# A change to a kernel

A Trainium2 kernel in raw Bass for eight cores. Each change is traced through the code before it is run; then its result is given, and at the end why.

## The inputs

From the reference program:

~~~python
D_MODEL = 2048
BATCH = 1
SEQ = 256
DEPTH = 1
CHUNK = 64
SSD_EXPAND = 2
SSD_D_INNER = SSD_EXPAND * D_MODEL
SSD_HEAD_DIM = 64
SSD_HEADS = SSD_D_INNER // SSD_HEAD_DIM
SSD_GROUPS = 8
SSD_HEADS_PER_GROUP = SSD_HEADS // SSD_GROUPS
SSD_STATE = 128
SSD_CONV = 4
SSD_CONV_DIM = SSD_D_INNER + 2 * SSD_GROUPS * SSD_STATE
SSD_NORM_GROUP = SSD_D_INNER // SSD_GROUPS
ATT_HEAD_DIM = 64
ATT_Q_HEADS = D_MODEL // ATT_HEAD_DIM
ATT_KV_HEADS = 8
ATT_GROUP = ATT_Q_HEADS // ATT_KV_HEADS
ATT_Q_WIDTH = ATT_Q_HEADS * ATT_HEAD_DIM
ATT_KV_WIDTH = ATT_KV_HEADS * ATT_HEAD_DIM
ATT_WINDOW = 128
WINDOW_CHUNKS = ATT_WINDOW // CHUNK
ATT_SCALE = ATT_HEAD_DIM ** -0.5
FFN_HIDDEN = -(-8 * D_MODEL // (3 * 256)) * 256
DEEPNORM_ALPHA = (2 * DEPTH) ** 0.25
DEEPNORM_BETA = (8 * DEPTH) ** -0.25
LN_EPS = 1e-5
RMS_EPS = 1e-5
IN_WIDTHS = (SSD_D_INNER, SSD_CONV_DIM, SSD_HEADS, ATT_Q_WIDTH, ATT_KV_WIDTH, ATT_KV_WIDTH, D_MODEL, D_MODEL)
N_IN = int(sum(IN_WIDTHS))
def setup_inputs(seed: int = 0) -> dict:
    key = jax.random.key(seed)
    ks = jax.random.split(key, 24)
    def nrm(k, shape, scale):
        return jax.random.normal(k, shape, F32) * scale
    x = jax.random.normal(ks[0], (BATCH, SEQ, D_MODEL), F32)
    w_in = nrm(ks[1], (DEPTH, D_MODEL, N_IN), D_MODEL ** -0.5)
    conv_w = nrm(ks[2], (DEPTH, SSD_CONV, SSD_CONV_DIM), SSD_CONV ** -0.5)
    conv_b = nrm(ks[3], (DEPTH, SSD_CONV_DIM), 0.02)
    dt0 = jnp.exp(jax.random.uniform(ks[4], (DEPTH, SSD_HEADS), F32, math.log(1e-3), math.log(1e-1)))
    dt_bias = dt0 + jnp.log(-jnp.expm1(-dt0))
    a_log = jnp.log(jax.random.uniform(ks[5], (DEPTH, SSD_HEADS), F32, 1.0, 16.0))
    d_skip = 1.0 + nrm(ks[6], (DEPTH, SSD_HEADS), 0.02)
    ssd_norm_w = 1.0 + nrm(ks[7], (DEPTH, SSD_D_INNER), 0.02)
    sinks = nrm(ks[8], (DEPTH, ATT_Q_HEADS), 1.0)
    w_pa = nrm(ks[9], (DEPTH, SSD_D_INNER, D_MODEL), SSD_D_INNER ** -0.5)
    w_pb = nrm(ks[10], (DEPTH, ATT_Q_WIDTH, D_MODEL), ATT_Q_WIDTH ** -0.5)
    w_o = nrm(ks[11], (DEPTH, D_MODEL, D_MODEL), DEEPNORM_BETA * D_MODEL ** -0.5)
    ln1_g = 1.0 + nrm(ks[12], (DEPTH, D_MODEL), 0.02)
    ln1_b = nrm(ks[13], (DEPTH, D_MODEL), 0.02)
    w_gu = nrm(ks[14], (DEPTH, D_MODEL, 2 * FFN_HIDDEN), D_MODEL ** -0.5)
    w_down = nrm(ks[15], (DEPTH, FFN_HIDDEN, D_MODEL), DEEPNORM_BETA * FFN_HIDDEN ** -0.5)
    ln2_g = 1.0 + nrm(ks[16], (DEPTH, D_MODEL), 0.02)
    ln2_b = nrm(ks[17], (DEPTH, D_MODEL), 0.02)
    return {"x": x, "w_in": w_in, "conv_w": conv_w, "conv_b": conv_b, "dt_bias": dt_bias,
            "a_log": a_log, "d_skip": d_skip, "ssd_norm_w": ssd_norm_w, "sinks": sinks,
            "w_pa": w_pa, "w_pb": w_pb, "w_o": w_o, "ln1_g": ln1_g, "ln1_b": ln1_b,
            "w_gu": w_gu, "w_down": w_down, "ln2_g": ln2_g, "ln2_b": ln2_b}
def setup_inputs(seed=0):
    import zlib
    import numpy as np
    out = dict(_drawn_inputs(seed))
    spreads = {}
    factors = {'conv_b': 7.481,
     'd_skip': 8.0,
     'ssd_norm_w': 8.0,
     'sinks': 56.905,
     'ln1_g': 2.783,
     'ln1_b': 2.667,
     'ln2_g': 8.444,
     'ln2_b': 8.216,
     'w_pb': 2.898}
    for name, (base, spread) in spreads.items():
        noise = np.random.default_rng([zlib.crc32(name.encode()), seed]).standard_normal(out[name].shape)
        drawn = base * np.exp(spread * noise) if base else spread * noise
        out[name] = __import__('jax').numpy.asarray(drawn.astype(out[name].dtype))
    for name, factor in factors.items():
        out[name] = (out[name] * factor).astype(out[name].dtype)
    return out
~~~

## The kernel

This version passes the check below. Parts that the changes do not touch are left out, as marked.

~~~python
from contextlib import ExitStack
import numpy as np
import concourse.bass as bass
from concourse import mybir
F32 = mybir.dt.float32
F32R = mybir.dt.float32r
ACT = mybir.ActivationFunctionType
ALU = mybir.AluOpType
AX = mybir.AxisListType
P = 128
CORES = 8
D_MODEL = 2048
SEQ = 256
OWN = SEQ // CORES
QUADS = P // OWN
QUAD_W = D_MODEL // QUADS
SSD_INNER = 2 * D_MODEL
SSD_HEADS = 64
SSD_GROUPS = 8
GROUP_HEADS = SSD_HEADS // SSD_GROUPS
SSD_STATE = 128
HEAD_DIM = 64
GROUP_W = SSD_INNER // SSD_GROUPS
CONV_TAPS = 4
CONV_DIM = SSD_INNER + 2 * SSD_GROUPS * SSD_STATE
Q_HEADS = 32
KV_HEADS = 8
KV_PAIRS = KV_HEADS // 2
ATT_CHUNK = 64
KEYS = 2 * ATT_CHUNK
KV_WIDTH = KV_HEADS * HEAD_DIM
FFN_HIDDEN = -(-8 * D_MODEL // (3 * 256)) * 256
HIDDEN_Q = FFN_HIDDEN // QUADS
HIDDEN_ROUNDS = [512, 512, HIDDEN_Q - 1024]
ALPHA = 2 ** 0.25
ATT_SCALE = HEAD_DIM ** -0.5
LN_EPS = 1e-5
RMS_EPS = 1e-5
Z_COL = 0
XS_COL = SSD_INNER
B_COL = XS_COL + SSD_INNER
C_COL = B_COL + SSD_GROUPS * SSD_STATE
DT_COL = Z_COL + SSD_INNER + CONV_DIM
Q_COL = DT_COL + SSD_HEADS
K_COL = Q_COL + Q_HEADS * HEAD_DIM
V_COL = K_COL + KV_WIDTH
GA_COL = V_COL + KV_WIDTH
GB_COL = GA_COL + D_MODEL
KT = D_MODEL // P
KT_H = FFN_HIDDEN // P
H_BLOCKS = HIDDEN_Q // P
CHUNK = 2048
RING = 10 * CHUNK
LOAD = 2 * CHUNK
LATE_RING, LATE_LOAD = 12 * CHUNK, 4 * CHUNK
LATE_TILE = 9
LANDINGS = 12
TAIL = 15
IN_FLIGHT = 2 * LOAD
TURNS = 3
FEATS = 6
HALF = CHUNK // 2
DT_HALF = (KT // 2 + 1) * SSD_HEADS
REACH = CONV_TAPS - 1
FIRST_LIGHTS = 6
LIGHTS_PER_GROUP = 12
W_Q, W_Z0, W_Z1, W_GA, W_GB, W_PB, W_PA, W_O, W_GU, W_DOWN = 0, 1, 2, 3, 4, 5, 6, 7, 8, 14
WIDE_TILES = [KT] * 6 + [2 * KT, KT] + [KT] * 6 + [KT_H + 1]
K_PAST, K_WIN, K_QSUM, K_SEL, K_KEYS = 0, 128, 256, 384, 512
K_TRI, K_CAUSAL, K_DIAG, K_VALID = 640, 672, 736, 768
K_WIDTH = 770
F_CONV = 0
F_BIAS = F_CONV + SSD_GROUPS * FEATS * CONV_TAPS
F_NORM = F_BIAS + SSD_GROUPS * FEATS
F_WIDTH = F_NORM + 2 * KT
PACK = K_WIDTH + F_WIDTH + KT * (REACH + OWN)
R_DT, R_ALOG, R_SKIP = KV_HEADS, KV_HEADS + SSD_HEADS, KV_HEADS + 2 * SSD_HEADS
R_SMALL = KV_HEADS + 3 * SSD_HEADS
def schedule():
    steps, count = [], {"chunk": 0, "turn": 0}
    def add(kind, *details, chunk=False, turns=0):
        c = t = None
        if chunk:
            c = count["chunk"]
            count["chunk"] += 1
        if turns:
            t = count["turn"]
            count["turn"] += turns
        steps.append((kind, c, t, details))
    wide = [(w, k) for w, n in enumerate(WIDE_TILES) for k in range(n)]
    at = [0]
    def lights(n):
        for w, k in wide[at[0]:at[0] + n]:
            add("wide", w, k, chunk=True)
        at[0] += n
# ... lines 96 to 144 left out
            lights(upto - LIGHTS_PER_GROUP * f // FEATS)
    rest = W_PA * KT + KT - at[0]
    for f in range(3):
        for kind, details, turns in extra[SSD_GROUPS, f]:
            add(kind, *details, turns=turns)
        lights(rest // 3 if f < 2 else rest - 2 * (rest // 3))
    lights(KT)
    add("merge", turns=1)
    add("ln_params", turns=4)
    lights(KT)
    add("norm", 0, turns=2)
    add("x1_turn", turns=1)
    for r in range(len(HIDDEN_ROUNDS)):
        lights(2 * KT)
        add("h_turn", r, turns=1)
    lights(KT_H + 1)
    add("norm", 1, turns=2)
    assert at[0] == len(wide)
    return steps
def chunk_cols(kind, details):
    if kind == "dt":
        return 2 * DT_HALF
    if kind == "wide":
        w, k = details
        if W_GU <= w < W_DOWN:
            return QUADS * HIDDEN_ROUNDS[(w - W_GU) // 2]
        if w == W_DOWN and k >= KT_H - 1:
            return HALF
    return CHUNK
def load_plan(chunk_steps):
    cols = [chunk_cols(kind, details) for kind, c, t, details in chunk_steps]
    total = len(cols)
    late, = (c for kind, c, t, details in chunk_steps if (kind,) + details == ("wide", W_PA, KT + LATE_TILE))
    lone = {total - 3, total - 2, total - 1}
    loads, held, chunk, at, begin = [], [], 0, 0, 0
    while chunk < total:
        ring, most = (LATE_RING, LATE_LOAD) if chunk >= late and chunk < total - TAIL else (LATE_RING if chunk >= late else RING, LOAD)
        if chunk == late:
            at = 0
            held.append((RING, LATE_RING, 1 + max(c for kind, c, t, details in chunk_steps if kind == "tall")))
        end = chunk + 1
        while (chunk not in lone and end < total and end not in lone and sum(cols[chunk:end + 1]) <= most):
            end += 1
        if chunk < late < end:
            end = late
        width = sum(cols[chunk:end])
        if at + width > ring:
            at = 0
        free = max([last for lo, hi, last in held if lo < at + width and hi > at], default=0)
        loads.append((chunk, end, at, width, free, begin))
        held.append((at, at + width, end))
        begin += P * width
        at += width
        chunk = end
    places = []
    for n, (first, end, at, width, free, begin) in enumerate(loads):
        assert n < LANDINGS or free >= loads[n - LANDINGS][1]
        for c in range(first, end):
            places.append((n, at + sum(cols[first:c]), cols[c]))
    return loads, places, places[late][0]
def hybrid_trunk(nc, a, out):
    steps = schedule()
    turn_of = {(kind,) + details: t for kind, c, t, details in steps if t is not None}
    chunk_steps = [s for s in steps if s[1] is not None]
    chunk_of = {(kind,) + details: c for kind, c, t, details in chunk_steps}
    loads, places, late_load = load_plan(chunk_steps)
    with ExitStack() as ctx:
        def sem(name):
            return ctx.enter_context(nc.semaphore(name))
        place = [(nc.sbuf_base + 63) // 64 * 64]
        def sbuf(name, *shape, dtype=F32, at=None):
            size = 4 * int(np.prod(shape))
            offset = place[0] if at is None else at[0]
            (place if at is None else at)[0] = offset + (size + 31) // 32 * 32
            assert offset + size <= nc.sbuf_usable_end, name
            return nc.alloc_sbuf_tensor_at(name + "_sb", [P, *shape], dtype, offset=offset)
# ... lines 221 to 233 left out
        cst, feat = pack[:, 0:K_WIDTH], pack[:, K_WIDTH:K_WIDTH + F_WIDTH]
# ... lines 235 to 237 left out
        after = sbuf("after", P)
        alpha_eye = sbuf("alpha_eye", P)
        rows = sbuf("rows", R_SMALL)
# ... lines 241 to 285 left out
        x1 = sbuf("x1", QUAD_W, at=mixer_only)
        x1_t = sbuf("x1_t", QUADS, P, at=mixer_only)
        gate_h = sbuf("gate_h", 512, at=mixer_only)
        hidden = sbuf("hidden", HIDDEN_Q, at=mixer_only)
        hidden_t = sbuf("hidden_t", H_BLOCKS, P, at=mixer_only)
        assert mixer_only[0] <= mixer_end
        quad_halves = sbuf("quad_halves", nc.vector.BN_STATS_DIM)
        quad_stat = sbuf("quad_stat", nc.vector.BN_AGGR_DIM)
        row_stat = sbuf("row_stat", 2)
        quad_dev = sbuf("quad_dev", 1)
        ln_rstd = sbuf("ln_rstd", 1)
        sqrt_warm = sbuf("sqrt_warm", 1)
        wide_ps = ctx.enter_context(nc.psum_tensor("wide_ps", [P, 2, 512], F32))
        tall_ps = ctx.enter_context(nc.psum_tensor("tall_ps", [P, 2, 512], F32))
        turn_ps = ctx.enter_context(nc.psum_tensor("turn_ps", [P, TURNS, 512], F32))
        y_ps = ctx.enter_context(nc.psum_tensor("y_ps", [P, 512], F32))[:]
        sinks = small[:, 0:KV_HEADS]
        dt_bias, a_log, d_skip = (small[:, o:o + SSD_HEADS] for o in (R_DT, R_ALOG, R_SKIP))
        rows_landed, consts_landed, params_landed = sem("rows_landed"), sem("consts_landed"), sem("params_landed")
# ... lines 305 to 309 left out
        chunk_used = sem("chunk_used")
        wide_taken = [sem(f"wide_taken{n}") for n in range(2)]
        kv_taken = sem("kv_taken")
        turn_done = sem("turn_done")
        turn_taken = [sem(f"turn_taken{n}") for n in range(TURNS)]
# ... lines 315 to 318 left out
        alog_exp, sp_arg, sp_exp, steps_ready = sem("alog_exp"), sem("sp_arg"), sem("sp_exp"), sem("steps_ready")
        own_terms_ready, seg_ready, decay_ready = sem("own_terms_ready"), sem("seg_ready"), sem("decay_ready")
        mix_ready, y_done, y_taken = sem("mix_ready"), sem("y_done"), sem("y_taken")
        y_var, y_sqrt, y_normed = sem("y_var"), sem("y_sqrt"), sem("y_normed")
        shifted, exp_done, prob_ready = sem("shifted"), sem("exp_done"), sem("prob_ready")
        merge_ready = sem("merge_ready")
        ln_quad, ln_dev, ln_sqrt = sem("ln_quad"), sem("ln_dev"), sem("ln_sqrt")
        warm_set = sem("warm_set")
        pool_step, consts_made = sem("pool_step"), sem("consts_made")
        ln_out = sem("ln_out")
        out_stored = sem("out_stored")
        dve_step = sem("dve_step")
        def wait_chunk(eng, c):
            eng.wait_ge(chunk_used, c + 1)
        def wait_landed(eng, n):
            eng.wait_ge(load_landed[n % LANDINGS], 16 * (n // LANDINGS + 1))
        def weights_of(c):
            n, at, width = places[c]
            return (ring if n < late_load else late_ring)[:, at:at + width]
        def wait_wide(eng, w):
            wait_chunk(eng, chunk_of["wide", w, WIDE_TILES[w] - 1])
        def wait_turn(eng, t):
            eng.wait_ge(turn_done, t + 1)
        def wait_turn_taken(eng, t):
            eng.wait_ge(turn_taken[t % TURNS], t // TURNS + 1)
        def wait_wide_taken(eng, w):
            eng.wait_ge(wide_taken[w % 2], w // 2 + 1)
        def turn(t):
            return turn_ps[:, t % TURNS, :]
        def wide(w):
            return wide_ps[:, w % 2, :]
        split_chunks = [s for s in chunk_steps if s[0] in ("dt", "kv") or s[0] == "tall" and s[3][1] != 1]
        split_index = {(kind,) + details: n for n, (kind, c, t, details) in enumerate(split_chunks)}
        def half_columns(kind, m):
            n = DT_HALF if kind == "dt" else HALF
            return slice(n * m, n * (m + 1))
        def wait_half_free(eng, index, m):
            if index and m == 0:
                eng.wait_ge(half_used, index)
            elif index:
                wait_chunk(eng, split_chunks[index - 1][1])
        def hidden_round(r):
            return sum(HIDDEN_ROUNDS[:r]), HIDDEN_ROUNDS[r]
        block = ctx.enter_context(nc.Block())
        @block.sync
        def _(sp_eng):
            sp_eng.dma_start(rows[0:QUADS], a["rows"]).then_inc(rows_landed, 16)
            sp_eng.dma_start(pack[:], a["pack"]).then_inc(consts_landed, 16)
            params = places[chunk_of["wide", W_PA, 0]][0]
            for n, (first, end, at, width, free, begin) in enumerate(loads):
                here = ring if n < late_load else late_ring
                if free:
                    sp_eng.wait_ge(chunk_used, free)
                if first >= len(places) - TAIL:
                    wait_landed(sp_eng, max(m for m in range(n - 1) if sum(loads[i][3] for i in range(m, n + 1)) > IN_FLIGHT))
                src = a["weights"][begin:begin + P * width].rearrange("(p c) -> p c", p=P)
                sp_eng.dma_start(here[:, at:at + width], src).then_inc(load_landed[n % LANDINGS], 16)
                if n == 0:
                    sp_eng.dma_start(x_raw[:].rearrange("p n k t -> p (n k t)"), a["x_win"]).then_inc(x_landed, 16)
                if n == params:
                    sp_eng.dma_start(ln_rows[0:QUADS], a["ln_rows"]).then_inc(params_landed, 16)
            for n in range(2):
                cols = slice(QUAD_W // 2 * n, QUAD_W // 2 * (n + 1))
                sp_eng.wait_ge(ln_out, 2 + n)
                sp_eng.dma_start(out[:, cols], res[:, cols]).then_inc(out_stored, 16)
            sp_eng.wait_ge(out_stored, 32)
        @block.gpsimd
        def _(pool):
            nc.gpsimd.memset(ones[:], 1.0).then_inc(pool_step, 1)
            nc.gpsimd.memset(alpha_eye[:], ALPHA).then_inc(pool_step, 1)
            nc.gpsimd.memset(kz[:], 0.0).then_inc(kz_zeroed, 1)
            nc.gpsimd.memset(sqrt_warm[:], 1.0).then_inc(warm_set, 1)
            pool.wait_ge(pool_step, 2)
            nc.gpsimd.affine_select(ident[:], ones[:], [[-1, P]], ALU.is_equal, 0.0, base=0, channel_multiplier=1
                                    ).then_inc(consts_made, 1)
            nc.gpsimd.affine_select(after[:], ones[:], [[-1, P]], ALU.is_gt, 0.0, base=0, channel_multiplier=1
                                    ).then_inc(consts_made, 1)
            nc.gpsimd.affine_select(alpha_eye[:], alpha_eye[:], [[-1, P]], ALU.is_equal, 0.0, base=0, channel_multiplier=1
                                    ).then_inc(consts_made, 1)
        @block.tensor
        def _(pe):
            def begin_turn(t):
                if t >= TURNS:
                    wait_turn_taken(pe, t - TURNS)
            def chunk_here(c):
                wait_landed(pe, places[c][0])
                return weights_of(c)
            def turn_tiles(t, tiles):
                begin_turn(t)
                for n, tile in enumerate(tiles):
                    mm = pe.transpose(turn(t)[:, P * n:P * n + P], tile, ident[:])
                mm.then_inc(turn_done, 1)
            def stationary(w, k):
                if w < W_PB:
                    return x_own[:, k, REACH:REACH + OWN]
                if w == W_PB:
                    src, n = yatt_t, k
                elif w == W_PA:
                    return y_t[:, k // KT, k % KT, :]
                else:
                    src, n = (merged_t if w == W_O else x1_t if w < W_DOWN else hidden_t), k
                return src[:, n // QUADS, OWN * (n % QUADS):OWN * (n % QUADS) + OWN]
            def wide_chunk(c, w, k):
                last = k == WIDE_TILES[w] - 1
                if k == 0 and w >= 2:
                    wait_wide_taken(pe, w - 2)
                if w == W_PB and k == 0:
                    for u in range(2):
                        wait_turn_taken(pe, turn_of["attend", u])
                if w == W_PA and k % KT == 0:
                    wait_turn_taken(pe, turn_of["y_turn", k // KT])
                if w == W_O and k == 0:
                    wait_turn_taken(pe, turn_of["merge",])
                if w == W_GU and k == 0:
                    wait_turn_taken(pe, turn_of["x1_turn",])
                if w == W_DOWN and k == 0:
                    for r in range(len(HIDDEN_ROUNDS)):
                        wait_turn_taken(pe, turn_of["h_turn", r])
                residual = w in (W_O, W_DOWN)
                if k == 0 and w == W_O:
                    for j in range(QUADS):
                        for b in range(QUADS):
                            pe.matmul(wide(w)[OWN * j:OWN * j + OWN, P * b:P * b + P], x_own[:, QUADS * j + b, REACH:REACH + OWN],
                                      alpha_eye[:], start=b == 0, stop=False, skip_group_check=True)
                elif k == 0 and w == W_DOWN:
                    for j in range(QUADS):
                        pe.matmul(wide(w)[OWN * j:OWN * j + OWN, :], alpha_eye[:, OWN * j:OWN * (j + 1)], x1[:],
                                  start=True, stop=False)
                n = HIDDEN_ROUNDS[(w - W_GU) // 2] if W_GU <= w < W_DOWN else QUAD_W
                first = 0
                if w == W_DOWN and k >= KT_H - 1:
                    n = QUAD_W // 2
                    first, k = n * (k - KT_H + 1), KT_H - 1
                weights = chunk_here(c)
                for j in range(QUADS):
                    mm = pe.matmul(wide(w)[OWN * j:OWN * j + OWN, first:first + n], stationary(w, k), weights[:, n * j:n * j + n],
                                   start=k == 0 and not residual, stop=last, skip_group_check=w == W_O)
                mm.then_inc(chunk_used, 1)
            def split_half(m, *chunk):
                done = 2 * split_index[chunk] + m + 1
                pe.wait_ge(hi_done, done)
                pe.wait_ge(lo_done, done)
                return w_hi[:, m, :], w_lo[:, m, :]
            def split_products(bank, step, *chunk):
                for m in range(2):
# ... lines 464 to 471 left out
                    if m == 0:
                        mm.then_inc(half_used, 1)
                mm.then_inc(chunk_used, 1)
            def tall_chunk(c, g, f):
                n = FEATS * g + f
                if n < 2:
                    pe.wait_ge(kv_taken, n + 1)
                else:
                    pe.wait_ge(proj_taken, n - 1)
                bank = tall_ps[:, n % 2, :]
                if f == 1:
                    weights = chunk_here(c)
                    for k in range(KT):
                        mm = pe.matmul(bank[:, 0:3 * (REACH + OWN)], weights[:, P * k:P * k + P],
                                       x_own[:, k:k + 1, :].to_broadcast([P, 3, REACH + OWN]),
                                       start=k == 0, stop=k == KT - 1)
                    mm.then_inc(chunk_used, 1)
                    return
                split_products(bank, P, "tall", g, f)
            pe.wait_ge(rows_landed, 16)
            pe.wait_ge(consts_landed, 16)
            for kind, c, t, details in steps:
# ... lines 494 to 513 left out
                elif kind == "kv":
                    for m in range(2):
# ... lines 516 to 523 left out
                        if m == 0:
                            mm.then_inc(half_used, 1)
                    mm.then_inc(chunk_used, 1)
                elif kind == "decay_sums":
                    pe.wait_ge(steps_ready, 1)
# ... lines 529 to 531 left out
                    pe.matmul(turn(t)[:, SSD_HEADS:2 * SSD_HEADS], cst[:, K_WIN:K_WIN + P], nda[:, 1, :], start=True, stop=True
                              ).then_inc(turn_done, 1)
                elif kind == "k_turn":
                    pe.wait_ge(kv_taken, 1)
                    turn_tiles(t, [k_tm[:, P * n:P * n + P] for n in range(KV_PAIRS)])
                elif kind == "tall":
                    tall_chunk(c, *details)
                elif kind == "wide":
                    wide_chunk(c, *details)
                elif kind == "decay":
                    pe.wait_ge(own_terms_ready, details[0] + 1)
                    begin_turn(t)
                    pe.matmul(turn(t)[:, 0:GROUP_HEADS * OWN], ones[:], own_terms[:].rearrange("p h l -> p (h l)"),
                              start=True, stop=True).then_inc(turn_done, 1)
                elif kind == "scores_cb":
                    g = details[0]
                    pe.wait_ge(conv_act, FEATS * g + 2)
                    begin_turn(t)
                    for m in range(2):
                        mm = pe.matmul(turn(t)[:, OWN * m:OWN * m + OWN], b_act[:, g % 2, P * m:P * m + P], c_act[:, g % 2, :],
                                       start=True, stop=True)
                    mm.then_inc(turn_done, 1)
                elif kind == "x_turn":
                    g, f = details
# ... lines 556 to 591 left out
                elif kind == "attend":
                    u = details[0]
                    wait_turn_taken(pe, turn_of["p_turn", u])
                    begin_turn(t)
                    for n in range(4):
                        pair = (4 * u + n) // 2
                        mm = pe.matmul(turn(t)[:, P * n:P * n + P], v_tm[:, P * pair:P * pair + P], prob_t[:, 4 * u + n, :],
                                       start=True, stop=True)
                    mm.then_inc(turn_done, 1)
                elif kind == "merge":
                    pe.wait_ge(merge_ready, 1)
                    turn_tiles(t, [merged[:, P * n:P * n + P] for n in range(QUADS)])
                elif kind == "norm":
                    n = details[0]
                    for u, (ready, stat) in enumerate(((ln_quad, quad_stat), (ln_dev, quad_dev))):
                        pe.wait_ge(ready, n + 1)
                        begin_turn(t + u)
                        pe.matmul(turn(t + u)[:, 0:2 - u], cst[:, K_QSUM:K_QSUM + P], stat[:], start=True, stop=True
                                  ).then_inc(turn_done, 1)
                elif kind == "x1_turn":
                    pe.wait_ge(ln_out, 1)
                    turn_tiles(t, [x1[:, P * n:P * n + P] for n in range(QUADS)])
                elif kind == "h_turn":
                    lo, size = hidden_round(details[0])
                    wait_wide_taken(pe, W_GU + 2 * details[0] + 1)
                    turn_tiles(t, [hidden[:, lo + P * n:lo + P * n + P] for n in range(size // P)])
        @block.scalar
        def _(act):
            A = nc.scalar.activation
            for kind, c, t, details in steps:
                if kind == "small":
                    wait_turn(act, t)
                    A(small[:], turn(t)[:, 0:R_SMALL], ACT.Copy).then_inc(turn_taken[t % TURNS], 1)
                    wait_turn_taken(act, t)
                    A(exp_alog[:], a_log, ACT.Exp).then_inc(alog_exp, 1)
                elif kind == "x_split":
# ... lines 628 to 630 left out
                elif kind in ("dt_split", "kv_split", "tall_split"):
                    chunk = (kind.removesuffix("_split"),) + details
                    weights, index = weights_of(chunk_of[chunk]), split_index[chunk]
                    wait_landed(act, places[chunk_of[chunk]][0])
                    if index == 0:
                        act.wait_ge(x_lo_done, 2)
# ... lines 637 to 695 left out
                elif kind == "p_turn":
                    u = details[0]
                    wait_turn(act, t)
                    A(prob_t[:, 4 * u:4 * u + 4, :].rearrange("p a t -> p (a t)"), turn(t), ACT.Copy
                      ).then_inc(turn_taken[t % TURNS], 1)
                elif kind == "attend":
                    u = details[0]
# ... lines 703 to 705 left out
                    A(yatt_t[HEAD_DIM:P, 2 * u:2 * u + 2, :], o[HEAD_DIM:P, 1], ACT.Copy
                      ).then_inc(turn_taken[t % TURNS], 1)
                elif kind in ("merge", "x1_turn"):
                    wait_turn(act, t)
                    dst = merged_t if kind == "merge" else x1_t
                    A(dst[:].rearrange("p a t -> p (a t)"), turn(t), ACT.Copy).then_inc(turn_taken[t % TURNS], 1)
                elif kind == "norm":
                    if details[0] == 0:
                        act.wait_ge(warm_set, 1)
                    A(sqrt_warm[:], sqrt_warm[:], ACT.Sqrt)
                    wait_turn_taken(act, t + 1)
                    A(ln_rstd[:], ln_rstd[:], ACT.Sqrt).then_inc(ln_sqrt, 1)
                elif kind == "h_turn":
                    lo, size = hidden_round(details[0])
                    wait_turn(act, t)
                    A(hidden_t[:, lo // P:(lo + size) // P, :].rearrange("p a t -> p (a t)"), turn(t)[:, 0:size], ACT.Copy
                      ).then_inc(turn_taken[t % TURNS], 1)
                elif kind == "wide" and details[1] == WIDE_TILES[details[0]] - 1:
                    w = details[0]
                    if w == W_Q:
                        wait_wide(act, w)
                        A(q_sb[:], wide(w), ACT.Copy, scale=ATT_SCALE).then_inc(wide_taken[w % 2], 1)
                    elif w in (W_Z0, W_Z1):
                        wait_wide(act, w)
                        A(z_act[:, w - W_Z0, :], wide(w), ACT.Silu).then_inc(wide_taken[w % 2], 1)
                    elif w in (W_GA, W_GB):
                        wait_wide(act, w)
                        A((gate_a if w == W_GA else gate_b)[:], wide(w), ACT.Sigmoid).then_inc(wide_taken[w % 2], 1)
                    elif W_GU <= w < W_DOWN and (w - W_GU) % 2 == 0:
                        wait_wide(act, w)
# ... lines 736 to 740 left out
        def _(dve):
            V = nc.vector
            stepped = [0]
            def link(ins):
                ins.then_inc(dve_step, 1)
                stepped[0] += 1
                dve.wait_ge(dve_step, stepped[0])
            def heads(v, g):
                return v[:, :, GROUP_HEADS * g:GROUP_HEADS * g + GROUP_HEADS].unsqueeze(3).to_broadcast([P, 2, GROUP_HEADS, OWN])
# ... lines 750 to 806 left out
            def shift_scores(u, t):
                half = slice(4 * u, 4 * u + 4)
                wait_turn(dve, t)
                keys = cst[:, K_KEYS:K_KEYS + KEYS].unsqueeze(1).to_broadcast([P, 4, KEYS])
                V.tensor_tensor(prob[:, half, :], turn(t).rearrange("p (a s) -> p a s", a=4), keys, ALU.add
                                ).then_inc(turn_taken[t % TURNS], 1)
                wait_turn_taken(dve, t)
                link(V.tensor_reduce(peak[:, half], prob[:, half, :], AX.X, ALU.max))
                link(V.tensor_tensor(peak[:, half], peak[:, half], sinks[:, half], ALU.max))
                link(V.tensor_tensor(sink_d[:, half], sinks[:, half], peak[:, half], ALU.subtract))
                V.tensor_tensor(prob[:, half, :], prob[:, half, :], peak[:, half].unsqueeze(2).to_broadcast([P, 4, KEYS]), ALU.subtract
                                ).then_inc(shifted, 1)
            def normalize(u):
                half = slice(4 * u, 4 * u + 4)
                dve.wait_ge(exp_done, u + 1)
                link(V.tensor_reduce(denom[:, half], prob[:, half, :], AX.X, ALU.add))
                link(V.tensor_tensor(denom[:, half], denom[:, half], sink_d[:, half], ALU.add))
                link(V.reciprocal(denom[:, half], denom[:, half]))
                V.tensor_tensor(prob[:, half, :], prob[:, half, :], denom[:, half].unsqueeze(2).to_broadcast([P, 4, KEYS]), ALU.mult
                                ).then_inc(prob_ready, 1)
            def layer_norm(n, t):
                w = W_O if n == 0 else W_DOWN
                wait_wide(dve, w)
                wait_turn_taken(dve, turn_of["ln_params",] + 3)
                link(V.bn_stats(quad_halves[:], wide(w)))
                V.bn_aggr(quad_stat[:], quad_halves[:]).then_inc(ln_quad, 1)
                wait_turn(dve, t)
                V.tensor_copy(row_stat[:], turn(t)[:, 0:2]).then_inc(turn_taken[t % TURNS], 1)
                wait_turn_taken(dve, t)
                link(V.tensor_tensor(quad_dev[:], quad_stat[:, 0:1], row_stat[:, 0:1], ALU.subtract))
                V.tensor_tensor(quad_dev[:], quad_dev[:], quad_dev[:], ALU.mult).then_inc(ln_dev, 1)
                V.scalar_tensor_tensor(res[:], wide(w), row_stat[:, 0:1], ln_par[:, 2 * n, :], ALU.subtract, ALU.mult
                                       ).then_inc(wide_taken[w % 2], 1)
                wait_wide_taken(dve, w)
                wait_turn(dve, t + 1)
                V.scalar_tensor_tensor(ln_rstd[:], turn(t + 1)[:, 0:1], LN_EPS, row_stat[:, 1:2], ALU.add, ALU.add
                                       ).then_inc(turn_taken[(t + 1) % TURNS], 1)
                dve.wait_ge(ln_sqrt, n + 1)
                link(V.reciprocal(ln_rstd[:], ln_rstd[:]))
                dst, parts = (x1, 1) if n == 0 else (res, 2)
                for h in range(parts):
                    cols = slice(QUAD_W // parts * h, QUAD_W // parts * (h + 1))
                    V.scalar_tensor_tensor(dst[:, cols], res[:, cols], ln_rstd[:], ln_par[:, 2 * n + 1, cols], ALU.mult, ALU.add
                                           ).then_inc(ln_out, 1)
            dve.wait_ge(consts_landed, 16)
            for kind, c, t, details in steps:
                if kind == "dt_sum":
# ... lines 854 to 972 left out
def constants(core):
    s, l = np.arange(P)[:, None], np.arange(P)[None, :]
    own = np.arange(OWN)[None, :]
    cst = np.zeros((P, K_WIDTH), np.float32)
    first = (core * OWN // ATT_CHUNK + 1) * ATT_CHUNK - SEQ
    own0 = core * OWN - first - P
    cst[:, K_PAST:K_PAST + P] = np.where(s < own0, 1.0, 0.0) + 0 * l
    cst[:, K_WIN:K_WIN + P] = np.where(l < own0, (s > l) & (s < own0), -1.0 * ((s >= own0) & (s <= l)))
    cst[:, K_QSUM:K_QSUM + P] = np.where(s % OWN == l % OWN, 1.0 / QUADS, 0.0)
    cst[:QUADS, K_SEL:K_SEL + P] = s[:QUADS] == l // OWN
    cst[:, K_KEYS:K_KEYS + KEYS] = np.where(np.arange(KEYS) + first + SEQ - KEYS >= 0, 0.0, -1e30)
    cst[:, K_TRI:K_TRI + OWN] = (s >= own0) & (s - own0 <= own)
    cst[:, K_CAUSAL:K_CAUSAL + OWN] = 1.0
    cst[:, K_CAUSAL + OWN:K_CAUSAL + 2 * OWN] = s - own0 <= own
    cst[:, K_DIAG:K_DIAG + OWN] = s - own0 == own
# ... lines 988 to 990 left out
def kernel(**inputs):
# ... lines 992 to 995 left out
    def row_tiles(w):
        return w.reshape(-1, P, w.shape[1])
    def quad_rows(w, blocks):
        return w.reshape(QUADS, blocks, P, -1).transpose(1, 0, 2, 3).reshape(QUADS * blocks, P, -1)
    def tall(g):
        starts = [B_COL + P * g, C_COL + P * g] + [XS_COL + GROUP_W * g + P * f for f in range(4)]
        return np.stack([row_tiles(w_in[:, o:o + P]).transpose(1, 0, 2).reshape(P, -1) for o in starts])
# ... lines 1003 to 1008 left out
    def gu_round(lo, size):
        return np.stack([quad_rows(gu[:, up, :, lo:lo + size].reshape(D_MODEL, -1), QUADS) for up in range(2)])
# ... lines 1011 to 1017 left out
    w_down = quad_rows(v["w_down"], H_BLOCKS)
    w_dt = row_tiles(w_in[:, DT_COL:Q_COL]).transpose(1, 0, 2).reshape(P, -1)
    parts = {
# ... lines 1021 to 1023 left out
        "w_wide": np.stack([row_tiles(w) for w in wides]),
        "w_pb": w_pb,
        "w_pa": np.concatenate([quad_rows(v["w_pa"][n * D_MODEL:(n + 1) * D_MODEL], 4) for n in range(2)]),
        "w_o": quad_rows(v["w_o"], QUADS),
        "w_gu": np.stack([gu_round(512 * r, 512) for r in range(2)]),
        "w_gu_last": gu_round(1024, HIDDEN_ROUNDS[2]),
        "w_down": w_down[:-1],
        "w_down_last": w_down[-1].reshape(P, QUADS, 2, -1).transpose(2, 0, 1, 3).reshape(2, P, -1),
    }
    def chunk_weights(kind, details):
        if kind == "dt":
            return parts["w_dt"]
        if kind == "kv":
            return parts["w_kv"][details[0]]
        if kind == "tall":
            return parts["w_tall"][details[0], details[1]]
        w, k = details
        if w < W_PB:
            return parts["w_wide"][w, k]
        if w == W_PB:
            return parts["w_pb"][k]
        if w == W_PA:
            return parts["w_pa"][k]
        if w == W_O:
            return parts["w_o"][k]
        if w == W_DOWN:
            return parts["w_down"][k] if k < KT_H - 1 else parts["w_down_last"][k - KT_H + 1]
        r, up = divmod(w - W_GU, 2)
        return parts["w_gu"][r, up, k] if r < 2 else parts["w_gu_last"][up, k]
    chunk_steps = [s for s in schedule() if s[1] is not None]
    weights = []
    for first, end, *rest in load_plan(chunk_steps)[0]:
        block = [chunk_weights(kind, details) for kind, c, t, details in chunk_steps[first:end]]
        weights.append(np.concatenate(block, axis=1).reshape(-1))
# ... lines 1058 to 1065 left out
    def columns(tokens):
        return np.ascontiguousarray(tokens.T.reshape(KT, P, -1).transpose(1, 0, 2))
    maps = []
    for core in range(CORES):
# ... lines 1070 to 1078 left out
    args = {n: nc.dram_tensor(n, w.shape, mybir.dt.from_np(w.dtype), kind="ExternalInput").ap() for n, w in maps[0].items()}
    out = nc.dram_tensor("out", (P, QUAD_W), F32, kind="ExternalOutput").ap()
    hybrid_trunk(nc, args, out)
    got = run_bass_kernel_spmd(nc, maps, core_ids=list(range(CORES)))
    rows = [r["out"].reshape(QUADS, OWN, QUAD_W).transpose(1, 0, 2).reshape(OWN, D_MODEL) for r in got.results]
    return np.concatenate(rows)[None]
~~~

## The check

Each version is built for the chip and then run in the instruction-level simulator with its race detector on. The run must end, and the outputs must be finite and agree with the reference within bounds. A version can fail by a data race, a semaphore race, a deadlock, NaN or inf, wrong values, a read of memory that it has not written, or a refusal by the build. The simulator fills memory that was never written with NaN and refuses most reads of bytes that still belong to an earlier tile.

## Change 1, to the kernel above

~~~diff
--- before.py
+++ after.py
@@ -54,6 +54,7 @@
 LOAD = 2 * CHUNK
 LATE_RING, LATE_LOAD = 12 * CHUNK, 4 * CHUNK
 LATE_TILE = 9
+TUPLES = 6
 LANDINGS = 12
 TAIL = 15
 IN_FLIGHT = 2 * LOAD
@@ -65,10 +66,11 @@
 FIRST_LIGHTS = 6
 LIGHTS_PER_GROUP = 12
 W_Q, W_Z0, W_Z1, W_GA, W_GB, W_PB, W_PA, W_O, W_GU, W_DOWN = 0, 1, 2, 3, 4, 5, 6, 7, 8, 14
-WIDE_TILES = [KT] * 6 + [2 * KT, KT] + [KT] * 6 + [KT_H + 1]
-K_PAST, K_WIN, K_QSUM, K_SEL, K_KEYS = 0, 128, 256, 384, 512
-K_TRI, K_CAUSAL, K_DIAG, K_VALID = 640, 672, 736, 768
-K_WIDTH = 770
+LAST_COLS = [256, 128, 128]
+WIDE_TILES = [KT] * 6 + [2 * KT, KT] + [KT] * 6 + [KT_H + len(LAST_COLS) - 1]
+K_PAST, K_WIN, K_SAME, K_SEL, K_KEYS = 0, 128, 256, 384, 512
+K_TRI, K_CAUSAL, K_DIAG, K_VALID, K_QUAD = 640, 672, 736, 768, 770
+K_WIDTH = 774
 F_CONV = 0
 F_BIAS = F_CONV + SSD_GROUPS * FEATS * CONV_TAPS
 F_NORM = F_BIAS + SSD_GROUPS * FEATS
@@ -148,17 +150,23 @@
         for kind, details, turns in extra[SSD_GROUPS, f]:
             add(kind, *details, turns=turns)
         lights(rest // 3 if f < 2 else rest - 2 * (rest // 3))
+    lights(KT // 2)
+    add("ln_params", turns=4)
+    lights(KT // 4)
+    add("residual", W_O)
+    lights(KT // 4)
+    add("merge", turns=1)
     lights(KT)
-    add("merge", turns=1)
-    add("ln_params", turns=4)
-    lights(KT)
-    add("norm", 0, turns=2)
+    add("norm", 0, turns=1)
     add("x1_turn", turns=1)
     for r in range(len(HIDDEN_ROUNDS)):
-        lights(2 * KT)
+        lights(KT + KT // 2)
+        if r == len(HIDDEN_ROUNDS) - 1:
+            add("residual", W_DOWN)
+        lights(KT // 2)
         add("h_turn", r, turns=1)
-    lights(KT_H + 1)
-    add("norm", 1, turns=2)
+    lights(WIDE_TILES[W_DOWN])
+    add("norm", 1, turns=1)
     assert at[0] == len(wide)
     return steps
 def chunk_cols(kind, details):
@@ -169,13 +177,13 @@
         if W_GU <= w < W_DOWN:
             return QUADS * HIDDEN_ROUNDS[(w - W_GU) // 2]
         if w == W_DOWN and k >= KT_H - 1:
-            return HALF
+            return QUADS * LAST_COLS[k - KT_H + 1]
     return CHUNK
 def load_plan(chunk_steps):
     cols = [chunk_cols(kind, details) for kind, c, t, details in chunk_steps]
     total = len(cols)
     late, = (c for kind, c, t, details in chunk_steps if (kind,) + details == ("wide", W_PA, KT + LATE_TILE))
-    lone = {total - 3, total - 2, total - 1}
+    lone = set(range(total - len(LAST_COLS) - 1, total))
     loads, held, chunk, at, begin = [], [], 0, 0, 0
     while chunk < total:
         ring, most = (LATE_RING, LATE_LOAD) if chunk >= late and chunk < total - TAIL else (LATE_RING if chunk >= late else RING, LOAD)
@@ -188,6 +196,8 @@
         if chunk < late < end:
             end = late
         width = sum(cols[chunk:end])
+        if most == LATE_LOAD:
+            at = -(-at // LATE_LOAD) * LATE_LOAD
         if at + width > ring:
             at = 0
         free = max([last for lo, hi, last in held if lo < at + width and hi > at], default=0)
@@ -289,10 +299,10 @@
         hidden = sbuf("hidden", HIDDEN_Q, at=mixer_only)
         hidden_t = sbuf("hidden_t", H_BLOCKS, P, at=mixer_only)
         assert mixer_only[0] <= mixer_end
-        quad_halves = sbuf("quad_halves", nc.vector.BN_STATS_DIM)
-        quad_stat = sbuf("quad_stat", nc.vector.BN_AGGR_DIM)
+        quad_tuples = sbuf("quad_tuples", len(LAST_COLS), TUPLES)
+        quad_spread = sbuf("quad_spread", QUADS * len(LAST_COLS) * TUPLES)
         row_stat = sbuf("row_stat", 2)
-        quad_dev = sbuf("quad_dev", 1)
+        ln_eps = sbuf("ln_eps", 1)
         ln_rstd = sbuf("ln_rstd", 1)
         sqrt_warm = sbuf("sqrt_warm", 1)
         wide_ps = ctx.enter_context(nc.psum_tensor("wide_ps", [P, 2, 512], F32))
@@ -322,7 +332,7 @@
         y_var, y_sqrt, y_normed = sem("y_var"), sem("y_sqrt"), sem("y_normed")
         shifted, exp_done, prob_ready = sem("shifted"), sem("exp_done"), sem("prob_ready")
         merge_ready = sem("merge_ready")
-        ln_quad, ln_dev, ln_sqrt = sem("ln_quad"), sem("ln_dev"), sem("ln_sqrt")
+        ln_quad, ln_sqrt = sem("ln_quad"), sem("ln_sqrt")
         warm_set = sem("warm_set")
         pool_step, consts_made = sem("pool_step"), sem("consts_made")
         ln_out = sem("ln_out")
@@ -357,12 +367,13 @@
                 eng.wait_ge(half_used, index)
             elif index:
                 wait_chunk(eng, split_chunks[index - 1][1])
+        def norm_pieces(n):
+            return len(LAST_COLS) if n else 1
         def hidden_round(r):
             return sum(HIDDEN_ROUNDS[:r]), HIDDEN_ROUNDS[r]
         block = ctx.enter_context(nc.Block())
         @block.sync
         def _(sp_eng):
-            sp_eng.dma_start(rows[0:QUADS], a["rows"]).then_inc(rows_landed, 16)
             sp_eng.dma_start(pack[:], a["pack"]).then_inc(consts_landed, 16)
             params = places[chunk_of["wide", W_PA, 0]][0]
             for n, (first, end, at, width, free, begin) in enumerate(loads):
@@ -387,7 +398,8 @@
             nc.gpsimd.memset(ones[:], 1.0).then_inc(pool_step, 1)
             nc.gpsimd.memset(alpha_eye[:], ALPHA).then_inc(pool_step, 1)
             nc.gpsimd.memset(kz[:], 0.0).then_inc(kz_zeroed, 1)
-            nc.gpsimd.memset(sqrt_warm[:], 1.0).then_inc(warm_set, 1)
+            nc.gpsimd.memset(sqrt_warm[:], 1.0)
+            nc.gpsimd.memset(ln_eps[:], LN_EPS).then_inc(warm_set, 1)
             pool.wait_ge(pool_step, 2)
             nc.gpsimd.affine_select(ident[:], ones[:], [[-1, P]], ALU.is_equal, 0.0, base=0, channel_multiplier=1
                                     ).then_inc(consts_made, 1)
@@ -419,8 +431,8 @@
                     src, n = (merged_t if w == W_O else x1_t if w < W_DOWN else hidden_t), k
                 return src[:, n // QUADS, OWN * (n % QUADS):OWN * (n % QUADS) + OWN]
             def wide_chunk(c, w, k):
-                last = k == WIDE_TILES[w] - 1
-                if k == 0 and w >= 2:
+                last = k == WIDE_TILES[w] - 1 or w == W_DOWN and k >= KT_H - 1
+                if k == 0 and w >= 2 and w not in (W_O, W_DOWN):
                     wait_wide_taken(pe, w - 2)
                 if w == W_PB and k == 0:
                     for u in range(2):
@@ -434,26 +446,28 @@
                 if w == W_DOWN and k == 0:
                     for r in range(len(HIDDEN_ROUNDS)):
                         wait_turn_taken(pe, turn_of["h_turn", r])
-                residual = w in (W_O, W_DOWN)
-                if k == 0 and w == W_O:
+                begun = w in (W_O, W_DOWN)
+                n = HIDDEN_ROUNDS[(w - W_GU) // 2] if W_GU <= w < W_DOWN else QUAD_W
+                first = 0
+                if w == W_DOWN and k >= KT_H - 1:
+                    piece = k - KT_H + 1
+                    first, n, k = sum(LAST_COLS[:piece]), LAST_COLS[piece], KT_H - 1
+                weights = chunk_here(c)
+                for j in range(QUADS):
+                    mm = pe.matmul(wide(w)[OWN * j:OWN * j + OWN, first:first + n], stationary(w, k), weights[:, n * j:n * j + n],
+                                   start=k == 0 and not begun, stop=last, skip_group_check=begun)
+                mm.then_inc(chunk_used, 1)
+            def residual(w):
+                wait_wide_taken(pe, w - 2)
+                if w == W_O:
                     for j in range(QUADS):
                         for b in range(QUADS):
                             pe.matmul(wide(w)[OWN * j:OWN * j + OWN, P * b:P * b + P], x_own[:, QUADS * j + b, REACH:REACH + OWN],
                                       alpha_eye[:], start=b == 0, stop=False, skip_group_check=True)
-                elif k == 0 and w == W_DOWN:
+                else:
                     for j in range(QUADS):
                         pe.matmul(wide(w)[OWN * j:OWN * j + OWN, :], alpha_eye[:, OWN * j:OWN * (j + 1)], x1[:],
-                                  start=True, stop=False)
-                n = HIDDEN_ROUNDS[(w - W_GU) // 2] if W_GU <= w < W_DOWN else QUAD_W
-                first = 0
-                if w == W_DOWN and k >= KT_H - 1:
-                    n = QUAD_W // 2
-                    first, k = n * (k - KT_H + 1), KT_H - 1
-                weights = chunk_here(c)
-                for j in range(QUADS):
-                    mm = pe.matmul(wide(w)[OWN * j:OWN * j + OWN, first:first + n], stationary(w, k), weights[:, n * j:n * j + n],
-                                   start=k == 0 and not residual, stop=last, skip_group_check=w == W_O)
-                mm.then_inc(chunk_used, 1)
+                                  start=True, stop=False, skip_group_check=True)
             def split_half(m, *chunk):
                 done = 2 * split_index[chunk] + m + 1
                 pe.wait_ge(hi_done, done)
@@ -538,6 +552,8 @@
                     tall_chunk(c, *details)
                 elif kind == "wide":
                     wide_chunk(c, *details)
+                elif kind == "residual":
+                    residual(*details)
                 elif kind == "decay":
                     pe.wait_ge(own_terms_ready, details[0] + 1)
                     begin_turn(t)
@@ -603,11 +619,11 @@
                     turn_tiles(t, [merged[:, P * n:P * n + P] for n in range(QUADS)])
                 elif kind == "norm":
                     n = details[0]
-                    for u, (ready, stat) in enumerate(((ln_quad, quad_stat), (ln_dev, quad_dev))):
-                        pe.wait_ge(ready, n + 1)
-                        begin_turn(t + u)
-                        pe.matmul(turn(t + u)[:, 0:2 - u], cst[:, K_QSUM:K_QSUM + P], stat[:], start=True, stop=True
-                                  ).then_inc(turn_done, 1)
+                    size = QUADS * TUPLES * norm_pieces(n)
+                    pe.wait_ge(ln_quad, n + 1)
+                    begin_turn(t)
+                    pe.matmul(turn(t)[:, 0:size], cst[:, K_SAME:K_SAME + P], quad_spread[:, 0:size], start=True, stop=True
+                              ).then_inc(turn_done, 1)
                 elif kind == "x1_turn":
                     pe.wait_ge(ln_out, 1)
                     turn_tiles(t, [x1[:, P * n:P * n + P] for n in range(QUADS)])
@@ -618,6 +634,7 @@
         @block.scalar
         def _(act):
             A = nc.scalar.activation
+            act.dma_start(rows[0:QUADS], a["rows"]).then_inc(rows_landed, 16)
             for kind, c, t, details in steps:
                 if kind == "small":
                     wait_turn(act, t)
@@ -713,8 +730,8 @@
                     if details[0] == 0:
                         act.wait_ge(warm_set, 1)
                     A(sqrt_warm[:], sqrt_warm[:], ACT.Sqrt)
-                    wait_turn_taken(act, t + 1)
-                    A(ln_rstd[:], ln_rstd[:], ACT.Sqrt).then_inc(ln_sqrt, 1)
+                    wait_turn_taken(act, t)
+                    A(ln_rstd[:], row_stat[:, 1:2], ACT.Sqrt, bias=ln_eps[:]).then_inc(ln_sqrt, 1)
                 elif kind == "h_turn":
                     lo, size = hidden_round(details[0])
                     wait_turn(act, t)
@@ -826,21 +843,27 @@
                                 ).then_inc(prob_ready, 1)
             def layer_norm(n, t):
                 w = W_O if n == 0 else W_DOWN
-                wait_wide(dve, w)
+                pieces = norm_pieces(n)
+                cols = [QUAD_W] if n == 0 else LAST_COLS
                 wait_turn_taken(dve, turn_of["ln_params",] + 3)
-                link(V.bn_stats(quad_halves[:], wide(w)))
-                V.bn_aggr(quad_stat[:], quad_halves[:]).then_inc(ln_quad, 1)
+                dve.wait_ge(consts_landed, 16)
+                for piece in range(pieces):
+                    wait_chunk(dve, chunk_of["wide", w, WIDE_TILES[w] - pieces + piece])
+                    first = sum(cols[:piece])
+                    stats = V.bn_stats(quad_tuples[:, piece, :], wide(w)[:, first:first + cols[piece]])
+                    if piece == pieces - 1:
+                        link(stats)
+                shape = [P, QUADS, TUPLES * pieces]
+                tuples = quad_tuples[:, 0:pieces, :].rearrange("p a s -> p (a s)").unsqueeze(1).to_broadcast(shape)
+                quad = cst[:, K_QUAD:K_QUAD + QUADS].unsqueeze(2).to_broadcast(shape)
+                V.tensor_tensor(quad_spread[:, 0:QUADS * TUPLES * pieces].rearrange("p (q s) -> p q s", q=QUADS), tuples, quad, ALU.mult
+                                ).then_inc(ln_quad, 1)
                 wait_turn(dve, t)
-                V.tensor_copy(row_stat[:], turn(t)[:, 0:2]).then_inc(turn_taken[t % TURNS], 1)
+                V.bn_aggr(row_stat[:], turn(t)[:, 0:QUADS * TUPLES * pieces]).then_inc(turn_taken[t % TURNS], 1)
                 wait_turn_taken(dve, t)
-                link(V.tensor_tensor(quad_dev[:], quad_stat[:, 0:1], row_stat[:, 0:1], ALU.subtract))
-                V.tensor_tensor(quad_dev[:], quad_dev[:], quad_dev[:], ALU.mult).then_inc(ln_dev, 1)
                 V.scalar_tensor_tensor(res[:], wide(w), row_stat[:, 0:1], ln_par[:, 2 * n, :], ALU.subtract, ALU.mult
                                        ).then_inc(wide_taken[w % 2], 1)
                 wait_wide_taken(dve, w)
-                wait_turn(dve, t + 1)
-                V.scalar_tensor_tensor(ln_rstd[:], turn(t + 1)[:, 0:1], LN_EPS, row_stat[:, 1:2], ALU.add, ALU.add
-                                       ).then_inc(turn_taken[(t + 1) % TURNS], 1)
                 dve.wait_ge(ln_sqrt, n + 1)
                 link(V.reciprocal(ln_rstd[:], ln_rstd[:]))
                 dst, parts = (x1, 1) if n == 0 else (res, 2)
@@ -978,7 +1001,8 @@
     own0 = core * OWN - first - P
     cst[:, K_PAST:K_PAST + P] = np.where(s < own0, 1.0, 0.0) + 0 * l
     cst[:, K_WIN:K_WIN + P] = np.where(l < own0, (s > l) & (s < own0), -1.0 * ((s >= own0) & (s <= l)))
-    cst[:, K_QSUM:K_QSUM + P] = np.where(s % OWN == l % OWN, 1.0 / QUADS, 0.0)
+    cst[:, K_SAME:K_SAME + P] = s % OWN == l % OWN
+    cst[:, K_QUAD:K_QUAD + QUADS] = s // OWN == l[:, :QUADS]
     cst[:QUADS, K_SEL:K_SEL + P] = s[:QUADS] == l // OWN
     cst[:, K_KEYS:K_KEYS + KEYS] = np.where(np.arange(KEYS) + first + SEQ - KEYS >= 0, 0.0, -1e30)
     cst[:, K_TRI:K_TRI + OWN] = (s >= own0) & (s - own0 <= own)
@@ -1027,8 +1051,6 @@
         "w_o": quad_rows(v["w_o"], QUADS),
         "w_gu": np.stack([gu_round(512 * r, 512) for r in range(2)]),
         "w_gu_last": gu_round(1024, HIDDEN_ROUNDS[2]),
-        "w_down": w_down[:-1],
-        "w_down_last": w_down[-1].reshape(P, QUADS, 2, -1).transpose(2, 0, 1, 3).reshape(2, P, -1),
     }
     def chunk_weights(kind, details):
         if kind == "dt":
@@ -1047,7 +1069,9 @@
         if w == W_O:
             return parts["w_o"][k]
         if w == W_DOWN:
-            return parts["w_down"][k] if k < KT_H - 1 else parts["w_down_last"][k - KT_H + 1]
+            piece = max(k - KT_H + 1, 0)
+            cols = slice(sum(LAST_COLS[:piece]), sum(LAST_COLS[:piece + 1])) if k >= KT_H - 1 else slice(None)
+            return w_down[k - piece].reshape(P, QUADS, -1)[:, :, cols].reshape(P, -1)
         r, up = divmod(w - W_GU, 2)
         return parts["w_gu"][r, up, k] if r < 2 else parts["w_gu_last"][up, k]
     chunk_steps = [s for s in schedule() if s[1] is not None]
~~~

### Trace

1. The hunks in diff order.
   - `TUPLES = 6`, `LAST_COLS = [256, 128, 128]`; W_DOWN gets 44 + 2 = 46 tiles. `K_QSUM` becomes `K_SAME`, `K_QUAD` is new at 770, and `K_WIDTH` is 774.
   - `schedule`: `ln_params` comes before `merge`, "residual" steps are added, and "norm" takes one turn.
   - `chunk_cols` and `load_plan`: last widths 1024, 512, 512; four lone chunks; late loads aligned to 8192 columns.
   - SBUF: `quad_tuples` (18), `quad_spread` (72) and `ln_eps` (1) are added; `quad_halves`, `quad_stat` and `quad_dev` go. Semaphore `ln_dev` goes.
   - The `rows` DMA moves from SP to ACT. Pool sets `ln_eps`.
   - PE: the bank wait and the residual matmuls leave `wide_chunk`; the last k is computed in three pieces; one norm matmul remains.
   - ACT: the square root reads `row_stat` with bias `ln_eps`. DVE: `layer_norm` takes statistics piece by piece.
   - Host: constants and slices of `w_down`.

2. Constants. K_VALID holds two columns, 768 and 769, so K_QUAD 770..773 is free. `s // OWN == l[:, :QUADS]` is (128, 4), which fits. K_SAME is 1 where s % 32 == l % 32. The packing lines of `constants` and `kernel` are partly left out, so nothing is concluded from them.

3. Late load plan. Does the new alignment break the landing assertion? From W_PA tile 25 there are 7 + 16 + 64 = 87 full chunks, 32 chunks of 1536, and 31 W_DOWN chunks before the 15-chunk tail.
   - That gives 21 loads of four, one of 3·2048 + 1536 = 7680, six of 5·1536 = 7680, one of 1536 + 3·2048 = 7680, and seven of 8192: 36 loads over three slots. The last ends at column 24576.
   - The tail starts at 0 with five pairs, a single, and the lone full chunk, which fill 12·2048 = 24576. The three pieces wrap to 0, 1024 and 1536.
   - Their `free` is the end of the first tail pair, seven to nine loads back, hence later than `loads[n - LANDINGS][1]`. The assertion holds, and `wait_ge(chunk_used, free)` protects the bytes.

4. Host order. `w_down[k - piece]` is index 43 for k = 43, 44, 45. The column slices are 0:256, 256:384 and 384:512, reshaped quadrant-major. PE reads `weights[:, n * j:n * j + n]` with n = 256, 128, 128. The widths 1024, 512 and 512 agree.

5. Residual for W_O. W_PA has 16 tiles left: 8, ln_params, 4, residual, 4, merge. Residual waits for wide 5 in bank 1, `wide_taken[1] >= 3`, while W_PA runs in bank 0. The line where DVE takes W_PB is among the omitted DVE lines, so whether that can block cannot be decided here. Inputs are `x_own` and `alpha_eye`. `start=b == 0` clears the bits of the quadrant; the later W_O chunks use start False and accumulate.

6. Residual for W_DOWN. It follows all 16 tiles of w = 12 and 8 tiles of w = 13. It waits for wide 12, bank 0, `wide_taken[0] >= 7`; the even gate tile is taken by ACT after w = 12's last chunk, which is already issued. w = 13 fills bank 1, so no start there clears bank 0. `x1` was waited for with `pe.wait_ge(ln_out, 1)` in the x1 turn, and norm 1 writes `res`. This closes.

7. Turn counts. Norm uses one turn, PE increments `turn_done` once, and DVE's `bn_aggr` increments `turn_taken` once. x1_turn receives t + 1. ACT's `wait_turn_taken(act, t)` precedes its read of `row_stat`. DVE overwrites `row_stat` in norm 1 only after `dve.wait_ge(ln_sqrt, n + 1)` of norm 0. The balance holds.

8. `ln_eps` and `sqrt_warm`. Two Pool memsets, with the increment on the second. Each Q7 core processes its own partitions in sequence, and the second completes only when all eight cores are done, so both values are present after `act.wait_ge(warm_set, 1)`. The `rows` DMA on ACT still increments `rows_landed` by 16, which PE awaits.

9. Statistics arithmetic. The masked tuples are 4·6 = 24 columns for norm 0 and 4·18 = 72 for norm 1. Column (q, s) on partition p sums over the partitions with the same token; the mask leaves only quadrant q, so every partition gets the four quadrants' tuples unaltered. `bn_aggr` then combines them, with unequal counts carried in the tuples. It has one PSUM input, and its output is two values in SBUF. DVE waits on the last `bn_stats` through `link`; the earlier two precede it on a strict FIFO engine. All 18 tuple values are written before use in norm 1.

10. Bank use during the pieces of norm 1. w = 14 sits in bank 0 of `wide_ps`, 512 fp32 = exactly one 2 KiB bank. DVE runs:
   `wait_chunk(dve, chunk_of["wide", w, WIDE_TILES[w] - pieces + piece])`
   For piece 0 this is tile 46 - 3 = 43. Let its chunk be c; DVE passes at `chunk_used >= c + 1` and issues `bn_stats` on columns 0:256, all 128 partitions.
   What keeps PE out of the bank meanwhile? After `mm.then_inc(chunk_used, 1)` for tile 43 PE goes to tile 44. `wide_chunk` there waits only in `chunk_here(c)` for the DMA landing. No wait on DVE exists: the k == 0 branches do not apply, and the next DVE increment tied to this bank is `wide_taken`, after all pieces.
   PE then writes columns 256:384 of the same bank in quadrants 0 to 3 in turn.

11. Does disjointness of columns close it? The PSUM page of the Trainium skill says that a TensorE write and a VectorE read of one bank and quadrant at the same time raise a collision even at disjoint columns, and asks that access be guarded by bank. The byte ranges differ, 0:256 against 256:384, but the bank and every quadrant match. The same holds for piece 1's read of 256:384 against tile 45's write of 384:512. Before the change, `wait_wide(dve, w)` held the read until the last chunk; that wait is now one per piece. A late DMA could separate them in time on one run, but nothing orders them.

12. Norm 0 has one piece: tile 16 - 1 = 15 is the last of W_O, so that read is ordered after all writes. The fault is confined to the final norm.

13. Weighing. The loads, turns, residual order and statistics arithmetic close on printed lines. The W_PB take is unseen. The decisive place is the piecewise `bn_stats`, which reads a PSUM bank that PE may still be writing, with no semaphore between. The forecast is a race reported as a PSUM bank conflict. The remaining doubt is whether the detector orders by bank or only by bytes.

Verdict before the run: it fails with a data race (chance of passing: 35 in 100).

### Result

The version failed with a data race.

~~~text
PsumBankConflict: PSUM bank conflict (core 0): PE WRITE(wide_ps) and the earlier DVE READ(wide_ps) both use PSUM bank 0, partitions 0-31, and nothing orders them: the earlier instruction is DVE instruction #472 and engine PE is only synchronized with DVE instructions through #471.
Prior Instruction I-5883 : DVE BNStats wait:S[chunk_used]>=341 out=[dt.float32@quad_tuples_sb_111_set:[[18, 128], [1, 6]]] in=[dt.float32@wide_ps_set:[[1024, 128], [1, 256]]] 
Current Instruction I-4136 :  PE Matmult wait:S[load_landed1]>=192 out=[dt.float32@wide_ps_set+256:[[1024, 32], [1, 128]]] in=[dt.float32@late_ring_sb_53_set+1024:[[24576, 128], [1, 128]], dt.float32@hidden_t_sb_110_set+1376:[[1408, 128], [1, 32]]] start_tensor_calc=False stop_tensor_calc=True tile_size=(128, 32) tile_position=(0, 0) 
~~~

## Trying a fix

Steps 10 and 11 found this: DVE #472, `BNStats` over 256 columns behind `chunk_used` >= 341, is piece 0; PE's write at `wide_ps_set+256` is tile 44. PE must wait for each non-last piece's statistics, piece 1 included; this keeps them between the chunks.

~~~diff
--- before.py
+++ after.py
@@ -333,5 +333,5 @@
         shifted, exp_done, prob_ready = sem("shifted"), sem("exp_done"), sem("prob_ready")
         merge_ready = sem("merge_ready")
-        ln_quad, ln_sqrt = sem("ln_quad"), sem("ln_sqrt")
+        ln_quad, ln_sqrt, ln_piece = sem("ln_quad"), sem("ln_sqrt"), sem("ln_piece")
         warm_set = sem("warm_set")
         pool_step, consts_made = sem("pool_step"), sem("consts_made")
@@ -452,4 +452,6 @@
                 if w == W_DOWN and k >= KT_H - 1:
                     piece = k - KT_H + 1
+                    if piece:
+                        pe.wait_ge(ln_piece, piece)
                     first, n, k = sum(LAST_COLS[:piece]), LAST_COLS[piece], KT_H - 1
                 weights = chunk_here(c)
@@ -854,4 +856,6 @@
                     if piece == pieces - 1:
                         link(stats)
+                    else:
+                        stats.then_inc(ln_piece, 1)
                 shape = [P, QUADS, TUPLES * pieces]
                 tuples = quad_tuples[:, 0:pieces, :].rearrange("p a s -> p (a s)").unsqueeze(1).to_broadcast(shape)
~~~

Tile 44 now waits for count 1 and tile 45 for count 2, so PE and DVE alternate on bank 0. Norm 0 has one piece and adds no count. A deadlock would need DVE to wait for tile 44 before piece 0; the message shows DVE reaching that read first. The second increment follows tile 44, hence PE's first wait. What remains is a fault hidden later in the final norm or in the values. Chance of passing: 88 in 100.

The patched version passed the check.

The run confirms the two added waits and finds no later fault; the patched version was not run on a chip. The patch cures the fault and keeps the pieces. "PE must wait" is too strong: DVE waiting for tile 45 before piece 0 would also order the bank. Given up is the overlap of the matmuls of tiles 44 and 45 with the preceding piece's statistics. The simulator's order of events, not the left-out DVE lines, supports the forecast about deadlock.

## Why change 1 failed

PSUM access by two engines has to be ordered by bank and quadrant, whatever the columns. The rule is that of the Trainium skill's PSUM page. Before the change, `wait_wide(dve, w)` protected the read: DVE began `bn_stats` only after the last chunk of the tile's group, when PE had no write left to make in that bank.

A run on a chip could go wrong: the same page reports `PSUM_COLLISION`, status 1004 and wrong read data when a TensorE write and a VectorE read overlap in this way. Whether these two instructions would overlap in time was not run.

The trace in hindsight. Steps 10 and 11 decided it, and both hold. The recount of step 3 agrees: 36 late loads ending at column 24576, and tail pieces at 0, 1024 and 1536. So do the `wide_taken` counts 3 and 7 of steps 5 and 6.

The result settles step 13's doubt: the detector orders by bank and partitions, not only by bytes. Step 11's second pair, piece 1's read against tile 45's write, was not named by the message; in the patched version the wait for `ln_piece` >= 2 orders it.

Step 1 is too broad where it says that the bank wait leaves `wide_chunk`: the diff drops it there only for W_O and W_DOWN.

Step 6 says that ACT takes w = 12, but the lines after that `wait_wide` are left out. Step 5 left the W_PB take open for the same reason. Step 9's claim that counts travel in the tuples rests on no printed line; the patched version still combines unequal pieces, and its outputs passed.

To carry over. When a change starts reading an accumulated PSUM tile by column pieces, check what orders each early read against the matmuls that still write other columns of the same bank and quadrants. A wait for the piece's own matmul is not enough.
